# Completion semaphores of the first modulation-weight loads, and the waits on them in the tensor engine's row sums

A Trainium2 kernel in raw Bass, reviewed for correctness before it was run.

## The reference

~~~python
import jax, jax.numpy as jnp
from jax import lax
import numpy as np
D_MODEL = 1024
BATCH = 1
SEQ = 512
DEPTH = 2
GRID_W = 64
CTX_LEN = 256
HEAD_DIM = 64
N_MIXERS = 4
GROUP_HEADS = D_MODEL // (N_MIXERS * HEAD_DIM)
GROUP_WIDTH = GROUP_HEADS * HEAD_DIM
KV_HEADS = GROUP_HEADS // 2
KV_WIDTH = KV_HEADS * HEAD_DIM
Q_BLOCK = 128
WINDOW = 128
ROPE_THETA = 10000.0
GLA_DK = HEAD_DIM // 2
GLA_KW = GROUP_HEADS * GLA_DK
GLA_GATE_RANK = 16
GLA_GATE_TAU = 16.0
GLA_CHUNK = 64
MLSTM_CHUNK = 64
D_FF = 4 * D_MODEL
N_MOD = 6
EPS = 1e-6
NEG = -1e30
IN_SPLITS = (GROUP_WIDTH, KV_WIDTH, KV_WIDTH,
             GROUP_WIDTH, KV_WIDTH, KV_WIDTH,
             GLA_KW, GLA_KW, GROUP_WIDTH, GROUP_WIDTH, 2 * GLA_GATE_RANK,
             GROUP_WIDTH, GROUP_WIDTH, GROUP_WIDTH, GROUP_WIDTH,
             2 * GROUP_HEADS, 2 * GROUP_HEADS)
IN_WIDTH = sum(IN_SPLITS)
kernel_name = 'hybrid_parallel_heads_dit_block'
def rms_norm(x, g):
    xf = x.astype(jnp.float32)
    y = xf * lax.rsqrt(jnp.mean(xf * xf, axis=-1, keepdims=True) + EPS)
    return (y * g.astype(jnp.float32)).astype(x.dtype)
def heads(a, dim=HEAD_DIM):
    return a.reshape(a.shape[:-1] + (-1, dim))
def _flip(a):
    return jnp.flip(a, axis=1)
def _ident(a):
    return a
def axial_rope(n_tokens):
    rows = n_tokens // GRID_W
    row = jnp.repeat(jnp.arange(rows, dtype=jnp.float32), GRID_W)
    col = jnp.tile(jnp.arange(GRID_W, dtype=jnp.float32), rows)
    n_freq = HEAD_DIM // 4
    inv = ROPE_THETA ** (-jnp.arange(n_freq, dtype=jnp.float32) / n_freq)
    ang = jnp.concatenate([row[:, None] * inv, col[:, None] * inv], axis=-1)
    return jnp.cos(ang), jnp.sin(ang)
def apply_rope(x, cos, sin):
    xf = x.astype(jnp.float32)
    x1, x2 = xf[..., 0::2], xf[..., 1::2]
    c, s = cos[:, None, :], sin[:, None, :]
    y = jnp.stack([x1 * c - x2 * s, x1 * s + x2 * c], axis=-1).reshape(x.shape)
    return y.astype(x.dtype)
def context_attention(q, k, v, sink):
    B_, L, H, d = q.shape
    G = k.shape[2]
    R = H // G
    qg = q.reshape(B_, L, G, R, d)
    s = jnp.einsum('blgrd,bmgd->bgrlm', qg, k, preferred_element_type=jnp.float32) * d ** -0.5
    if sink is not None:
        s_sink = jnp.broadcast_to(sink.astype(jnp.float32).reshape(1, G, R, 1, 1), s.shape[:-1] + (1,))
        s = jnp.concatenate([s, s_sink], axis=-1)
    w = jax.nn.softmax(s, axis=-1)[..., :L]
    o = jnp.einsum('bgrlm,bmgd->blgrd', w.astype(v.dtype), v)
    return o.reshape(B_, L, H * d)
def global_block_attention(q, k, v, k_c, v_c):
    B_, S, H, d = q.shape
    G = k.shape[2]
    R = H // G
    nb = S // Q_BLOCK
    scale = d ** -0.5
    qb = q.reshape(B_, nb, Q_BLOCK, G, R, d).transpose(1, 0, 2, 3, 4, 5)
    def one_block(qi):
        s_lat = jnp.einsum('bqgrd,bkgd->bgrqk', qi, k, preferred_element_type=jnp.float32) * scale
        s_ctx = jnp.einsum('bqgrd,bcgd->bgrqc', qi, k_c, preferred_element_type=jnp.float32) * scale
        w = jax.nn.softmax(jnp.concatenate([s_lat, s_ctx], axis=-1), axis=-1).astype(v.dtype)
        return (jnp.einsum('bgrqk,bkgd->bqgrd', w[..., :S], v)
                + jnp.einsum('bgrqc,bcgd->bqgrd', w[..., S:], v_c))
    o = lax.map(one_block, qb)
    return o.transpose(1, 0, 2, 3, 4, 5).reshape(B_, S, H * d)
def window_block_attention(q, k, v, k_c, v_c, sink):
    B_, S, H, d = q.shape
    G = k.shape[2]
    R = H // G
    L = k_c.shape[1]
    nb = S // Q_BLOCK
    scale = d ** -0.5
    pad = ((0, 0), (Q_BLOCK, Q_BLOCK), (0, 0), (0, 0))
    kp = jnp.pad(k, pad).reshape(B_, nb + 2, Q_BLOCK, G, d)
    vp = jnp.pad(v, pad).reshape(B_, nb + 2, Q_BLOCK, G, d)
    kw = jnp.concatenate([kp[:, :-2], kp[:, 1:-1], kp[:, 2:]], axis=2)
    vw = jnp.concatenate([vp[:, :-2], vp[:, 1:-1], vp[:, 2:]], axis=2)
    qb = q.reshape(B_, nb, Q_BLOCK, G, R, d)
    s_win = jnp.einsum('bnqgrd,bnkgd->bngrqk', qb, kw, preferred_element_type=jnp.float32) * scale
    qpos = jnp.arange(nb)[:, None] * Q_BLOCK + jnp.arange(Q_BLOCK)[None, :]
    kpos = jnp.arange(nb)[:, None] * Q_BLOCK - Q_BLOCK + jnp.arange(3 * Q_BLOCK)[None, :]
    ok = ((jnp.abs(qpos[:, :, None] - kpos[:, None, :]) <= WINDOW)
          & (kpos >= 0)[:, None, :] & (kpos < S)[:, None, :])
    s_win = jnp.where(ok[None, :, None, None], s_win, NEG)
    s_ctx = jnp.einsum('bnqgrd,bcgd->bngrqc', qb, k_c, preferred_element_type=jnp.float32) * scale
    s_sink = jnp.broadcast_to(sink.astype(jnp.float32).reshape(1, 1, G, R, 1, 1), s_ctx.shape[:-1] + (1,))
    w = jax.nn.softmax(jnp.concatenate([s_win, s_ctx, s_sink], axis=-1), axis=-1).astype(v.dtype)
    K3 = 3 * Q_BLOCK
    o = (jnp.einsum('bngrqk,bnkgd->bnqgrd', w[..., :K3], vw)
         + jnp.einsum('bngrqc,bcgd->bnqgrd', w[..., K3:K3 + L], v_c))
    return o.reshape(B_, S, H * d)
def gla_scan(q, k, v, log_a, state):
    B_, T, H, _ = q.shape
    dv = v.shape[-1]
    nc = T // GLA_CHUNK
    tri = jnp.tril(jnp.ones((GLA_CHUNK, GLA_CHUNK), dtype=bool))
    def chunks(a):
        return a.astype(jnp.float32).reshape(B_, nc, GLA_CHUNK, H, a.shape[-1]).transpose(1, 0, 3, 2, 4)
    def step(S, inp):
        qc, kc, vc, la = inp
        b = jnp.cumsum(la, axis=2)
        rel = jnp.where(tri[:, :, None], b[:, :, :, None, :] - b[:, :, None, :, :], -jnp.inf)
        scores = jnp.einsum('bhtd,bhsd,bhtsd->bhts', qc, kc, jnp.exp(rel))
        o = (jnp.einsum('bhts,bhsv->bhtv', scores, vc)
             + jnp.einsum('bhtd,bhdv->bhtv', qc * jnp.exp(b), S))
        b_end = b[:, :, -1:, :]
        S = (jnp.exp(b_end[:, :, 0, :])[..., None] * S
             + jnp.einsum('bhsd,bhsv->bhdv', kc * jnp.exp(b_end - b), vc))
        return S, o
    S, o = lax.scan(step, state, (chunks(q), chunks(k), chunks(v), chunks(log_a)))
    return o.transpose(1, 0, 3, 2, 4).reshape(B_, T, H, dv), S
def mlstm_scan(q, k, v, i_pre, log_f, state):
    B_, T, H, _ = q.shape
    dv = v.shape[-1]
    nc = T // MLSTM_CHUNK
    tri = jnp.tril(jnp.ones((MLSTM_CHUNK, MLSTM_CHUNK), dtype=bool))
    def chunks4(a):
        return a.astype(jnp.float32).reshape(B_, nc, MLSTM_CHUNK, H, a.shape[-1]).transpose(1, 0, 3, 2, 4)
    def chunks3(a):
        return a.astype(jnp.float32).reshape(B_, nc, MLSTM_CHUNK, H).transpose(1, 0, 3, 2)
    def step(carry, inp):
        C, n, m = carry
        qc, kc, vc, ic, fc = inp
        F = jnp.cumsum(fc, axis=-1)
        logw = jnp.where(tri, F[..., :, None] - F[..., None, :] + ic[..., None, :], -jnp.inf)
        log_inter = F + m[..., None]
        m_t = jnp.maximum(log_inter, jnp.max(logw, axis=-1))
        w = jnp.exp(logw - m_t[..., None])
        w_inter = jnp.exp(log_inter - m_t)
        qk = jnp.einsum('bhtd,bhsd->bhts', qc, kc) * w
        num = (jnp.einsum('bhts,bhsv->bhtv', qk, vc)
               + w_inter[..., None] * jnp.einsum('bhtd,bhdv->bhtv', qc, C))
        den = jnp.sum(qk, axis=-1) + w_inter * jnp.einsum('bhtd,bhd->bht', qc, n)
        h = num / jnp.maximum(jnp.abs(den), jnp.exp(-m_t))[..., None]
        F_end = F[..., -1]
        log_end = F_end[..., None] - F + ic
        m_new = jnp.maximum(F_end + m, jnp.max(log_end, axis=-1))
        w_end = jnp.exp(log_end - m_new[..., None])
        decay = jnp.exp(F_end + m - m_new)
        C = decay[..., None, None] * C + jnp.einsum('bhs,bhsd,bhsv->bhdv', w_end, kc, vc)
        n = decay[..., None] * n + jnp.einsum('bhs,bhsd->bhd', w_end, kc)
        return (C, n, m_new), h
    state, h = lax.scan(step, state, (chunks4(q), chunks4(k), chunks4(v), chunks3(i_pre), chunks3(log_f)))
    return h.transpose(1, 0, 3, 2, 4).reshape(B_, T, H, dv), state
def mixer_global_gqa(z, zc, p, cos, sin, ctx_out):
    q = apply_rope(rms_norm(heads(z[0]), p['g_q_a']), cos, sin)
    k = apply_rope(rms_norm(heads(z[1]), p['g_k_a']), cos, sin)
    v = heads(z[2])
    k_c = rms_norm(heads(zc[1]), p['g_k_a'])
    v_c = heads(zc[2])
    o = global_block_attention(q, k, v, k_c, v_c)
    o_c = context_attention(rms_norm(heads(zc[0]), p['g_q_a']), k_c, v_c, None) if ctx_out else None
    return o, o_c
def mixer_window_gqa(z, zc, p, cos, sin, ctx_out):
    q = apply_rope(rms_norm(heads(z[0]), p['g_q_b']), cos, sin)
    k = apply_rope(rms_norm(heads(z[1]), p['g_k_b']), cos, sin)
    v = heads(z[2])
    k_c = rms_norm(heads(zc[1]), p['g_k_b'])
    v_c = heads(zc[2])
    o = window_block_attention(q, k, v, k_c, v_c, p['sink_b'])
    o_c = context_attention(rms_norm(heads(zc[0]), p['g_q_b']), k_c, v_c, p['sink_b']) if ctx_out else None
    return o, o_c
def mixer_gla(z, zc, p):
    def prep(parts):
        q, k, v, r, g = parts
        return (heads(q, GLA_DK) * GLA_DK ** -0.5, heads(k, GLA_DK), heads(v), heads(r), g)
    lat, ctx = prep(z), prep(zc)
    def log_decay(g, d):
        g_d = g[..., d * GLA_GATE_RANK:(d + 1) * GLA_GATE_RANK]
        pre = g_d @ p['w_gla_gate'][d] + p['b_gla_gate'][d]
        return heads(jax.nn.log_sigmoid(pre.astype(jnp.float32)) / GLA_GATE_TAU, GLA_DK)
    B_ = lat[0].shape[0]
    outs, outs_c = [], []
    for d in range(2):
        fl = _flip if d == 1 else _ident
        s0 = jnp.zeros((B_, GROUP_HEADS, GLA_DK, HEAD_DIM), jnp.float32)
        o_c, s_ctx = gla_scan(fl(ctx[0]), fl(ctx[1]), fl(ctx[2]), fl(log_decay(ctx[4], d)), s0)
        o_l, _ = gla_scan(fl(lat[0]), fl(lat[1]), fl(lat[2]), fl(log_decay(lat[4], d)), s_ctx)
        outs.append(fl(o_l))
        outs_c.append(fl(o_c))
    def finish(o, r):
        y = rms_norm(o, p['g_gla_out']) * jax.nn.silu(r.astype(jnp.float32))
        return y.reshape(y.shape[:2] + (GROUP_WIDTH,)).astype(r.dtype)
    return finish(outs[0] + outs[1], lat[3]), finish(outs_c[0] + outs_c[1], ctx[3])
def mixer_mlstm(z, zc, p):
    def prep(parts):
        q, k, v, o, i_pre, f_pre = parts
        return (heads(q), heads(k) * HEAD_DIM ** -0.5, heads(v), heads(o), i_pre, f_pre)
    lat, ctx = prep(z), prep(zc)
    def gates(parts, d):
        sl = slice(d * GROUP_HEADS, (d + 1) * GROUP_HEADS)
        ig = parts[4][..., sl].astype(jnp.float32) + p['b_mlstm_i'][d].astype(jnp.float32)
        lf = jax.nn.log_sigmoid(parts[5][..., sl].astype(jnp.float32) + p['b_mlstm_f'][d].astype(jnp.float32))
        return ig, lf
    B_ = lat[0].shape[0]
    outs, outs_c = [], []
    for d in range(2):
        fl = _flip if d == 1 else _ident
        st0 = (jnp.zeros((B_, GROUP_HEADS, HEAD_DIM, HEAD_DIM), jnp.float32),
               jnp.zeros((B_, GROUP_HEADS, HEAD_DIM), jnp.float32),
               jnp.zeros((B_, GROUP_HEADS), jnp.float32))
        ig_c, lf_c = gates(ctx, d)
        ig_l, lf_l = gates(lat, d)
        h_c, st_ctx = mlstm_scan(fl(ctx[0]), fl(ctx[1]), fl(ctx[2]), fl(ig_c), fl(lf_c), st0)
        h_l, _ = mlstm_scan(fl(lat[0]), fl(lat[1]), fl(lat[2]), fl(ig_l), fl(lf_l), st_ctx)
        outs.append(fl(h_l))
        outs_c.append(fl(h_c))
    def finish(h, o):
        y = jax.nn.sigmoid(o.astype(jnp.float32)) * rms_norm(h, p['g_mlstm_out'])
        return y.reshape(y.shape[:2] + (GROUP_WIDTH,)).astype(o.dtype)
    return finish(outs[0] + outs[1], lat[3]), finish(outs_c[0] + outs_c[1], ctx[3])
def squared_relu_mlp(h, w1, w2):
    return jnp.square(jax.nn.relu(h @ w1)) @ w2
def hybrid_layer(x, xc, mod, mod_c, p, cos, sin, ctx_out):
    sh1, sc1, ga1, sh2, sc2, ga2 = jnp.split(mod[:, None, :], N_MOD, axis=-1)
    sh1c, sc1c, ga1c, sh2c, sc2c, ga2c = jnp.split(mod_c, N_MOD, axis=-1)
    offs = np.cumsum(IN_SPLITS)[:-1].tolist()
    h = rms_norm(x, p['g_norm1']) * (1.0 + sc1) + sh1
    hc = rms_norm(xc, p['g_norm1']) * (1.0 + sc1c) + sh1c
    z = jnp.split(h @ p['w_in'], offs, axis=-1)
    zc = jnp.split(hc @ p['w_in'], offs, axis=-1)
    o_a, oc_a = mixer_global_gqa(z[0:3], zc[0:3], p, cos, sin, ctx_out)
    o_b, oc_b = mixer_window_gqa(z[3:6], zc[3:6], p, cos, sin, ctx_out)
    o_c, oc_c = mixer_gla(z[6:11], zc[6:11], p)
    o_d, oc_d = mixer_mlstm(z[11:17], zc[11:17], p)
    y = jnp.concatenate([o_a, o_b, o_c, o_d], axis=-1) @ p['w_out']
    x = x + ga1 * y
    x = x + ga2 * squared_relu_mlp(rms_norm(x, p['g_norm2']) * (1.0 + sc2) + sh2, p['w_mlp1'], p['w_mlp2'])
    if ctx_out:
        yc = jnp.concatenate([oc_a, oc_b, oc_c, oc_d], axis=-1) @ p['w_out']
        xc = xc + ga1c * yc
        xc = xc + ga2c * squared_relu_mlp(rms_norm(xc, p['g_norm2']) * (1.0 + sc2c) + sh2c, p['w_mlp1'], p['w_mlp2'])
    return x, xc
def setup_inputs(seed: int = 0) -> dict:
    key = jax.random.key(seed)
    ks = jax.random.split(key, 24)
    f32 = jnp.float32
    nrm = lambda k, shape, s: jax.random.normal(k, shape, f32) * s
    D = D_MODEL
    return {
        'x': nrm(ks[0], (BATCH, SEQ, D), 1.0),
        'c': nrm(ks[1], (BATCH, D), 1.0),
        'ctx': nrm(ks[2], (BATCH, CTX_LEN, D), 1.0),
        'c_ctx': nrm(ks[3], (D,), 1.0),
        'w_mod': nrm(ks[4], (DEPTH, D, N_MOD * D), 0.5 * D ** -0.5),
        'b_mod': nrm(ks[5], (DEPTH, N_MOD * D), 0.02),
        'g_norm1': 1.0 + nrm(ks[6], (DEPTH, D), 0.02),
        'g_norm2': 1.0 + nrm(ks[7], (DEPTH, D), 0.02),
        'w_in': nrm(ks[8], (DEPTH, D, IN_WIDTH), D ** -0.5),
        'g_q_a': 1.0 + nrm(ks[9], (DEPTH, HEAD_DIM), 0.02),
        'g_k_a': 1.0 + nrm(ks[10], (DEPTH, HEAD_DIM), 0.02),
        'g_q_b': 1.0 + nrm(ks[11], (DEPTH, HEAD_DIM), 0.02),
        'g_k_b': 1.0 + nrm(ks[12], (DEPTH, HEAD_DIM), 0.02),
        'sink_b': nrm(ks[13], (DEPTH, GROUP_HEADS), 0.5),
        'w_gla_gate': nrm(ks[14], (DEPTH, 2, GLA_GATE_RANK, GLA_KW), GLA_GATE_RANK ** -0.5),
        'b_gla_gate': nrm(ks[15], (DEPTH, 2, GLA_KW), 0.1),
        'g_gla_out': 1.0 + nrm(ks[16], (DEPTH, HEAD_DIM), 0.02),
        'b_mlstm_i': nrm(ks[17], (DEPTH, 2, GROUP_HEADS), 0.1),
        'b_mlstm_f': 3.0 + nrm(ks[18], (DEPTH, 2, GROUP_HEADS), 0.5),
        'g_mlstm_out': 1.0 + nrm(ks[19], (DEPTH, HEAD_DIM), 0.02),
        'w_out': nrm(ks[20], (DEPTH, D, D), D ** -0.5),
        'w_mlp1': nrm(ks[21], (DEPTH, D, D_FF), D ** -0.5),
        'w_mlp2': nrm(ks[22], (DEPTH, D_FF, D), D_FF ** -0.5),
    }
def reference(x, c, ctx, c_ctx, w_mod, b_mod, g_norm1, g_norm2, w_in, g_q_a, g_k_a, g_q_b, g_k_b, sink_b,
              w_gla_gate, b_gla_gate, g_gla_out, b_mlstm_i, b_mlstm_f, g_mlstm_out, w_out, w_mlp1, w_mlp2):
    cos, sin = axial_rope(x.shape[1])
    s_c = jax.nn.silu(c)
    s_cc = jax.nn.silu(c_ctx)
    xc = ctx
    for l in range(DEPTH):
        mod = s_c @ w_mod[l] + b_mod[l]
        mod_c = s_cc @ w_mod[l] + b_mod[l]
        p = {'g_norm1': g_norm1[l], 'g_norm2': g_norm2[l], 'w_in': w_in[l],
             'g_q_a': g_q_a[l], 'g_k_a': g_k_a[l], 'g_q_b': g_q_b[l], 'g_k_b': g_k_b[l], 'sink_b': sink_b[l],
             'w_gla_gate': w_gla_gate[l], 'b_gla_gate': b_gla_gate[l], 'g_gla_out': g_gla_out[l],
             'b_mlstm_i': b_mlstm_i[l], 'b_mlstm_f': b_mlstm_f[l], 'g_mlstm_out': g_mlstm_out[l],
             'w_out': w_out[l], 'w_mlp1': w_mlp1[l], 'w_mlp2': w_mlp2[l]}
        x, xc = hybrid_layer(x, xc, mod, mod_c, p, cos, sin, l < DEPTH - 1)
    return x
_drawn_inputs = setup_inputs
def setup_inputs(seed=0):
    import zlib
    import numpy as np
    out = dict(_drawn_inputs(seed))
    spreads = {}
    factors = {'g_norm1': 6.718,
     'g_norm2': 4.381,
     'g_q_a': 8.0,
     'g_k_a': 8.0,
     'g_q_b': 8.0,
     'g_k_b': 8.0,
     'sink_b': 8.0,
     'b_gla_gate': 8.0,
     'g_gla_out': 8.0,
     'b_mlstm_i': 64.0,
     'g_mlstm_out': 64.0}
    for name, (base, spread) in spreads.items():
        noise = np.random.default_rng([zlib.crc32(name.encode()), seed]).standard_normal(out[name].shape)
        drawn = base * np.exp(spread * noise) if base else spread * noise
        out[name] = __import__('jax').numpy.asarray(drawn.astype(out[name].dtype))
    for name, factor in factors.items():
        out[name] = (out[name] * factor).astype(out[name].dtype)
    return out
~~~

## The kernel before

This version passed the check below.

Parts that the change does not touch are left out, as marked.

~~~python
import numpy as np
import concourse.bass as bass
from concourse import mybir
F32 = mybir.dt.float32
F32R = mybir.dt.float32r
BF16 = mybir.dt.bfloat16
U8 = mybir.dt.uint8
ALU = mybir.AluOpType
ACT = mybir.ActivationFunctionType
AX_X = mybir.AxisListType.X
P = 128
D_MODEL = 1024
SEQ = 512
CTX = 256
T = SEQ + CTX
DEPTH = 2
GRID_W = 64
HD = 64
KD = D_MODEL // P
TILES = T // P
LAT_TILES = SEQ // P
GLA_DK = 32
GATE_RANK = 16
GLA_TAU = 16.0
ROPE_THETA = 10000.0
EPS = 1e-6
BIG = 1e30
N_MOD = 6
WC = 256
MOD_SLOTS = N_MOD * D_MODEL // WC
IN_SLOTS = 12
OUT_SLOTS = D_MODEL // WC
QUARTERS = 4
BLOCKS = 4
PROJ = IN_SLOTS + OUT_SLOTS
LAYER_SLOTS = PROJ + QUARTERS * 2 * BLOCKS
PHASES = 14
FIRST_MODS = 8
FEATS = 13
G_OF = (0, 0, 1, 2, 2, 3)
MOD_AT = ((0, 0), (0, 1), (1, 0), (2, 0), (2, 1), (3, 0), (3, 1), (4, 0))
IN_MODS = len(MOD_AT)
OUT_MODS = (8, 0)
Q_MODS = 2
Q_ROWS = 8
M_ROWS = Q_ROWS * (QUARTERS - 1)
ROW_SLOTS = (0, 2, 4, 5)
ROW_AT = (4, 8, 17, 21, 25, 29, 33, 37)
ROWS = M_ROWS + len(ROW_AT)
QW1 = 4
QW2 = 4
Y_PHASES = (1, 2, 5)
FRESH = (0, 1, 2)
PAST_SUMS = (1, 4, 5)
LAST_OF_X = {8: (0, 0), 11: (1, 1), 12: (0, 1), 13: (1, 0)}
PREP_AT = 41
OUT_PARTS = ((0, 4), (4, 7), (7, 8))
LOW_PARTS = 4
KEEP_PARTS = 3
FEAT_OF = {(0, 0): 6, (0, 1): 7, (1, 0): 12, (3, 0): 10, (3, 1): 11, (4, 0): 8, (4, 1): 9,
           (6, 0): 0, (6, 1): 1, (7, 0): 2, (7, 1): 3, (8, 0): 4, (8, 1): 5}
GROUPS = [(s, m) for s in range(IN_SLOTS) for m in range(2) if (s, m) != (1, 1)]
VC_SLOT, VD_SLOT, VAB_SLOT, R_SLOT = 2, 5, 9, 10
LEVELS_AT = 22
IN_BANK = (4, 5, 6, 7, 6)
GATE_U = 4
Q_FEATS = (0, 1, 3, 4, 6, 8, 9)
ORDER = ((4, 5, 0, 1, 2, 3), (5, 4, 3, 2, 1, 0))
LEVELS = (64, 32, 16, 8, 4, 2, 1)
C_IDENT, C_BLOCK, C_SWAP = 0, P, 2 * P
C_COS = 3 * P
C_SIN = C_COS + SEQ
C_SEL = C_SIN + SEQ
C_HM = C_SEL + 8
C_KEEP = C_HM + 8
C_LEVEL = C_KEEP
C_LEFT = C_LEVEL + 8 * P
C_RIGHT = C_LEFT + P
C_ALL = C_RIGHT + P
V_C = 0
V_CC = KD
V_L = 2 * KD
LV_BMOD, LV_G1, LV_G2, LV_GB = 0, 48, 56, 64
LV_GQK = 65
LV_BG = 69
LV = 71
V_ALL = V_L + LV
LV1_AT = KD
LV1 = LV1_AT + LV
class Tally:
    def __init__(self):
        self.n = 0
        self.term = None
    def add(self, k=1):
        self.n += k
        return self.at(0)
    def at(self, back):
        v = self.n + back
        return v if self.term is None else self.term + v
    def enter(self, i, per):
        self.start, self.per = self.n, per
        if i is not None:
            self.term = i * per
    def leave(self, times):
        assert self.n - self.start == self.per, (self.n, self.start, self.per)
        self.n = self.start + self.per * times
        self.term = None
def build(nc, x_in, ctx_in, w_big, w_mod, vecs, consts, gla_gate, rows, out):
    def place(name, off, shape, dt=F32):
# ... lines 110 to 117 left out
    RX = cur[0]
# ... lines 119 to 164 left out
    TB = T * 4
    RH = cur[0]
    RS = RH + KD * TB
    RU = RS + KD * TB
    RV = RU + 16 * TB
    END = RV + 6 * 260 * 4 + 6 * 256 * 4 + 6 * 512 * 4
# ... lines 171 to 175 left out
    SLOT = KD * WC * 4
# ... lines 177 to 179 left out
    cload = place("cload", RU, [C_ALL - C_KEEP])
    mod_b = place("mod_b", RU + SLOT, [KD, WC])
    vin = place("vin", RH, [P])
    vin1 = place("vin1", RH + P * 4, [P])
# ... lines 184 to 193 left out
    SPARE = RU + 15 * TB
# ... lines 195 to 204 left out
    HALF = T // 2
    OPB = 4 * HALF * 4
# ... lines 207 to 257 left out
    ps = nc.alloc_psum_tensor("ps", [P, 4096], F32)
    x_keep = nc.dram_tensor("x_keep", (P, KD * T), F32).ap()
    row_m = raw_m[:].rearrange("p k m -> p (k m)").rearrange("p (x k) -> p x k", x=2)
    cs_row = nc.dram_tensor("cs_row", (1, D_MODEL), F32).ap()
    row_w = raw[1][:].rearrange("p k m -> p (k m)")[:, 0:D_MODEL]
    row_c = raw[1][:].rearrange("p k m -> p (k m)")[:, D_MODEL:2 * D_MODEL]
    op_cache = nc.dram_tensor("op_cache", (7, 2, P, 4 * HALF), F32).ap()
# ... lines 265 to 270 left out
    S = {}
    def sem(name):
        if name not in S:
            S[name] = nc.alloc_semaphore(name)
# ... lines 275 to 281 left out
    def in_mod(l, s, m):
        return FIRST_MODS + MOD_AT.index((s, m)) if l == 0 and (s, m) in MOD_AT else None
    def out_mod(l, k):
        return FIRST_MODS + IN_MODS + k
    MLP_MODS = FIRST_MODS + IN_MODS + OUT_MODS[0]
    MODS_1 = MLP_MODS + QUARTERS * Q_MODS
# ... lines 288 to 297 left out
    def buf(P_):
        return P_ % 3 if P_ < 7 else (P_ + 1) % 3
    def slot_landed(j):
        return sem(f"slot_landed{j}")
    IN_BUF = (3, 2, 2)
    def x_spans(l, th):
# ... lines 304 to 331 left out
    N_W = MLP_1 + QUARTERS * (QW1 + QW2)
# ... lines 333 to 339 left out
    def slot_done(w):
        l = min(w // PROJ, 1)
        s_ = w - PROJ * l
        return l * (2 * PROJ - 1 + 2 * PHASES * QUARTERS) + 2 * (s_ + 1) - (1 if s_ >= 1 else 0)
    def n_q(l):
        return T if l < DEPTH - 1 else SEQ
    def token_tiles(l, s, m):
        if l == DEPTH - 1 and s >= R_SLOT:
            return 2 * m, 2
        return ((0, 4), (4, 2))[m]
    def group_of(s, m):
        return GROUPS.index((s, m))
    def evacuated(l, g):
        done = GROUPS[:g + 1]
        n_ft = sum(q in FEAT_OF for q in done)
        if GROUPS[g] in FEAT_OF:
            return sem("ft_ready"), FEATS * l + n_ft
        return sem("vt_ready"), 10 * l + len(done) - n_ft
    def halves(l):
        return [(0, 3), (3, 3 if l == 0 else 1)]
    def level_half(tile, l, li, hf):
        n = n_q(l)
        return tile[:, 0:n].rearrange("p (n w h) -> p n w h", w=2, h=LEVELS[li - 1])[:, :, hf, :]
    def level_ref(l, li, d):
        h = LEVELS[li - 1]
        at = level_half(bb[d], l, li, d)[:, :, h - 1 if d == 0 else 0]
        return bc(at, h)
    blk = nc.Block()
    with blk:
        @blk.sync
        def _(sp):
            sp.dma_start(vin[0:V_ALL, :], vecs[0:V_ALL, :]).then_inc(sem("c_landed"), 16)
            sp.dma_start(vin1[0:LV1, :], vecs[V_ALL:V_ALL + LV1, :]).then_inc(sem("c_landed"), 16)
            sp.dma_start(cst[:], consts[:, 0:C_KEEP]).then_inc(sem("c_landed"), 16)
            for j in range(TILES):
                src = x_in[cols(j), :] if j < LAT_TILES else ctx_in[cols(j - LAT_TILES), :]
                sp.dma_start(xin[j][:], src).then_inc(sem(f"tile_landed{j}"), 16)
            mods = Tally()
            los, sums, wts = Tally(), Tally(), Tally()
            def load_mod(idx, to=raw[1]):
                if mods.term is not None or mods.n > 0:
                    sp.wait_ge(sem("mod_summed"), mods.at(0))
                sp.dma_start(to[:], idx).then_inc(sem("mod_landed"), 16)
                mods.add()
            def load_w(idx, w):
                if w == PROJ:
                    sp.wait_ge(sem("mw_lo"), 2 * PHASES * (QUARTERS - 1) + 24)
                elif w == MLP_1 + 1:
                    sp.wait_ge(sem("row_done"), ROWS)
                elif w > MLP_1:
                    sp.wait_ge(sem("lo_ready"), wts.at(-1))
                elif w > 0:
                    sp.wait_ge(sem("lo_ready"), w)
                sp.dma_start(raw[raw_of(w)][:], idx).then_inc(landed(w)[0], 16)
                wts.add()
            def load_row(i):
                if i > M_ROWS:
                    sp.wait_ge(sem("row_done"), i)
                at = i % 2 * D_MODEL
                sp.dma_start(row_w, w_mod[MODS_1 + i // 2][:, at:at + D_MODEL]).then_inc(sem("row_landed"), 16)
            def load_block(name, i, part):
                b = ("11", "12", "21", "22").index(name)
                n = PROJ + part * BLOCKS + b
                if isinstance(i, int):
                    src = wslot(n + 2 * BLOCKS * i)
                else:
                    src = w_big[bass.ds(i[0] * (2 * BLOCKS) + n + 2 * BLOCKS * i[1], 1)].rearrange(
                        "o p (k m) -> p (o k) m", k=KD)
                sp.dma_start(mlp_raw[name][:], src).then_inc(tile_landed(name), 16)
            def wslot(n):
                return w_big[n].rearrange("p (k m) -> p k m", k=KD)
            def mslot(n):
                return w_mod[n].rearrange("p (k m) -> p k m", k=KD)
            load_w(wslot(0), 0)
            for i in range(FIRST_MODS // 2):
                for j in (i, FIRST_MODS // 2 + i):
                    sp.dma_start(first_mod[j][:], mslot(j)).then_inc(slot_landed(j), 16)
            load_mod(mslot(FIRST_MODS))
            load_w(wslot(1), 1)
            sp.wait_ge(sem("x_trans"), TILES)
            sp.dma_start(mod_b[:], mslot(FIRST_MODS + 1)).then_inc(sem("mod_landed"), 16)
            mods.add()
            sp.dma_start(cload[:], consts[:, C_KEEP:C_ALL]).then_inc(sem("masks_landed"), 16)
            sp.wait_ge(sem("cs_ready"), 1)
            sp.dma_start(cs_row.rearrange("o (k p) -> p (o k)", p=P), cs[:, :, 0],
                         allow_slow_non_contiguous=True).then_inc(sem("row_landed"), 16)
            for l in range(DEPTH):
                sp.dma_start(rowc[:], rows[l:l + 1, :].to_broadcast([P, rows.shape[1]])).then_inc(sem("lay_landed"), 16)
                sp.dma_start(wg[:], gla_gate[l]).then_inc(sem("lay_landed"), 16)
                w0, d0 = l * PROJ, l * LAYER_SLOTS
                for s in range(IN_SLOTS):
                    for m in range(2):
                        if in_mod(l, s + 1, m) is not None:
                            load_mod(mslot(in_mod(l, s + 1, m)))
                    load_w(wslot(d0 + s + 2), w0 + s + 2)
                    for i, q in enumerate(ROW_AT):
                        if l == 1 and i > 0 and (q - 1) // 4 == s:
                            load_row(M_ROWS + i)
                    if s == 0:
                        sp.wait_ge(sem("t_ready"), KD + 3 * KD * l)
                    if s < KEEP_PARTS:
                        ks = slice(s * KD // KEEP_PARTS, (s + 1) * KD // KEEP_PARTS)
                        sp.dma_start(x_keep.rearrange("p (k t) -> p k t", k=KD)[:, ks, :],
                                     xT[:, ks, :]).then_inc(sem("x_kept"), 16)
                if l == 0:
                    load_mod(mslot(out_mod(l, 0)))
                sp.wait_ge(sem("qk_ready"), 6 * (l + 1))
                sp.wait_ge(sem("x_kept"), 16 * KEEP_PARTS * (l + 1))
                sp.dma_start(xT[:], x_keep.rearrange("p (k t) -> p k t", k=KD)).then_inc(sem("x_back"), 16)
                load_w(wslot(d0 + IN_SLOTS + 2), w0 + IN_SLOTS + 2)
                if l == 0:
                    load_mod(mslot(out_mod(l, 1)))
                load_w(wslot(d0 + IN_SLOTS + 3), w0 + IN_SLOTS + 3)
                if l == DEPTH - 1:
                    load_w(wslot(d0 + PROJ), MLP_1)
                    load_w(wslot(d0 + PROJ + 1), MLP_1 + 1)
                    with sp.Fori(0, QUARTERS - 1) as i:
                        wts.enter(i, 8)
                        for s in range(2, QW1 + QW2 + 2):
                            load_w(w_big[bass.ds(i * 8 + (d0 + PROJ + s), 1)].rearrange("o p (k m) -> p (o k) m", k=KD),
                                   MLP_1 + s)
                    wts.leave(QUARTERS - 1)
                    for s in range(2, QW1 + QW2):
                        load_w(wslot(d0 + PROJ + 8 * (QUARTERS - 1) + s), MLP_1 + 8 * (QUARTERS - 1) + s)
                    continue
                sp.wait_ge(sem("big_done"), slot_done(w0 + IN_SLOTS))
                load_block("21", 0, 0)
                load_block("22", 0, 0)
                load_mod(mslot(out_mod(l, 2)))
                load_mod(mslot(out_mod(l, 3)))
                sp.wait_ge(sem("lo_ready"), PROJ)
                load_block("11", 0, 0)
                for k in range(4, OUT_MODS[0] - 1):
                    load_mod(mslot(out_mod(l, k)))
                sp.wait_ge(sem("d_ready"), 1)
                load_mod(mslot(out_mod(l, OUT_MODS[0] - 1)), raw_m)
                load_block("12", 0, 0)
                load_mod(mslot(MLP_MODS), raw_m)
                sp.wait_ge(sem("row_landed"), 16)
                sp.dma_start(row_cm[:], cs_row.to_broadcast([P, D_MODEL])).then_inc(sem("row_landed"), 16)
                bigs = Tally()
                bigs.n = slot_done(PROJ - 1)
                def mlp_loads(i, off, first, last):
                    def mod(j):
                        if i is None:
                            load_mod(mslot(MLP_MODS + Q_MODS * off + j), raw_m)
                        else:
                            load_mod(w_mod[bass.ds(i * Q_MODS + (MLP_MODS + Q_MODS * off + j), 1)]
                                     .rearrange("o p (k m) -> p (o k) m", k=KD), raw_m)
                    def block(name, ahead, part):
                        load_block(name, off + ahead if i is None else (i, off + ahead), part)
                    def op_store(P_):
                        sp.wait_ge(sem("op_lo"), 4 + P_)
                        for x, t in enumerate((op_hi, op_lo)):
                            sp.dma_start(op_cache[P_, x].rearrange("p (k t) -> p k t", k=4),
                                         t[buf(P_)][:].bitcast(F32)).then_inc(slot_landed(buf(P_)), 16)
                    def op_load(P_, ahead=0):
                        sp.wait_ge(sem("big_done"), bigs.at(2 * op_user_before(P_) + 2 + 2 * PHASES * ahead))
                        for x, t in enumerate((op_hi, op_lo)):
                            sp.dma_start(t[buf(P_)][:].bitcast(F32),
                                         op_cache[P_, x].rearrange("p (k t) -> p k t", k=4)).then_inc(slot_landed(buf(P_)), 16)
                    def row_pair(r, ahead=0):
                        n = MODS_1 + Q_ROWS // 2 * (off + ahead - 1) + r
                        if r > 0:
                            sp.wait_ge(sem("row_done"), rows_n.at(2 * r))
                        if i is None:
                            src = mslot(n)
                        else:
                            src = w_mod[bass.ds(i * (Q_ROWS // 2) + n, 1)].rearrange("o p (k m) -> p (o k) m", k=KD)
# ... lines 509 to 539 left out
                    if not last:
# ... lines 541 to 549 left out
                        op_load(1, 1)
                        sp.wait_ge(sem("mod_summed"), mods.at(0))
                        row_pair(0, 1)
                        op_load(2, 1)
# ... lines 554 to 558 left out
                rows_n = Tally()
                looped = [(sums, 16), (los, 2 * PHASES), (mods, Q_MODS), (bigs, 2 * PHASES), (rows_n, Q_ROWS)]
                mlp_loads(None, 0, True, False)
                with sp.Fori(0, QUARTERS - 2) as i:
# ... lines 563 to 658 left out
        def _(act):
# ... lines 660 to 664 left out
            def split_hi(w, i=None):
                if w >= N_W:
                    return
                land, n = landed(w)
                if i is not None:
                    act.wait_ge(land, i * 64 + n)
                    act.wait_ge(sem("big_done"), i * 16 + slot_done(w - 2))
# ... lines 672 to 746 left out
            def norm(l, which, n_t, x_total, split=None):
# ... lines 748 to 753 left out
                else:
                    rstd(slice(0, n_t), bank(4, 0, n_t))
                if split is not None:
                    split_hi(split)
                sh = modt[l][:].rearrange("p (m c) -> p m c", c=2)
# ... lines 759 to 1031 left out
            def mlp_quarter(l, n_t, first, last, norm_next=False):
                h = n_t // 2
                def high_a(P_):
# ... lines 1035 to 1037 left out
                    if first and 0 <= u < 7:
                        act.wait_ge(slot_landed(buf(u)), 16 + 32 * (u // 3 + 1))
                    t0 = 4 if first and part else 0
                    src_t = h_mlp if part != 1 else hid
# ... lines 1042 to 1103 left out
            for l in range(DEPTH):
# ... lines 1105 to 1151 left out
                def counted():
                    for t, per in looped:
                        if t is not own:
                            t.add(per)
                mlp_quarter(l, n_t, True, False)
# ... lines 1157 to 1169 left out
        def _(dve):
# ... lines 1171 to 1209 left out
            def mod_out(s, i=None, src=bank(6, 0, 4)):
                dve.wait_ge(sem("mod_used"), mod_n.at(FIRST_MODS + 1))
                mod_n.add()
                if i is None and s < MODS_L1:
                    a, b = modall[:, 4 * s:4 * s + 4], lvec(0, LV_BMOD + 2 * s, 2)
                elif i is None:
                    a, b = modall[:, 4 * s:4 * s + 4], vcol[1][:, 2 * (s - MODS_L1):2 * (s - MODS_L1) + 2]
                else:
# ... lines 1218 to 1221 left out
            def mod_copy(src=bank(7, 256, WC), ahead=1):
                dve.wait_ge(sem("mod_summed"), sum_n.at(ahead))
                dve.wait_ge(sem("mod_used"), sum_n.at(FIRST_MODS))
                v.tensor_copy(mod_part[:], src).then_inc(sem("mod_copied"), 1)
                sum_n.add()
            m_first = 2 * (MODS_1 - MOD_SLOTS)
            def row_sum(w, c_, m, i=None):
                at = 2 * (MOD_SLOTS * 2 + m)
                to = modall[:, at:at + 1] if i is None else modall[:, bass.ds(i * (2 * Q_ROWS) + at, 1)]
                v.scalar_tensor_tensor(w, w, 1.0, c_, ALU.mult, ALU.mult, accum_out=to).then_inc(sem("row_done"), 1)
            def row_bias(a, b):
# ... lines 1233 to 1261 left out
            def norm(l, which, n_t):
# ... lines 1263 to 1268 left out
                def first_gain(j):
                    dve.wait_ge(sem("mod_cols"), j + 1)
                    for m in (2 * j, FIRST_MODS + 2 * j):
                        ins = v.tensor_tensor(mt[:, m:m + 2, :], bank(6, 2 * m, 4).rearrange("p (m c) -> p m c", c=2),
                                              bc(lvec(0, LV_BMOD + m, 2), 2), ALU.add)
# ... lines 1274 to 1314 left out
            def in_proj(l):
                pending = None
                for s in range(IN_SLOTS):
                    for m in range(2):
                        q = 4 * s + 2 * m
                        if pending is not None and (s, m) in GROUPS:
                            mod_out(pending)
                            pending = None
                        if in_mod(l, s, m) is not None:
                            pending = in_mod(l, s, m)
                            if s == 0:
# ... lines 1326 to 1488 left out
            def mlstm_gates(l, part):
                gates = ft[12]
                R, F = slice(0, 36), slice(64, 100)
# ... lines 1492 to 1771 left out
            def t_sum(l, n_t, part, n, first):
# ... lines 1773 to 1775 left out
                if n != 2:
                    P_ = 7 * part + {1: 2, 3: 4, 4: 6}[n]
# ... lines 1778 to 1780 left out
                    if first and 0 <= u < 7:
                        dve.wait_ge(slot_landed(buf(u)), 16 + 32 * (u // 3 + 1))
                if n == 1:
                    if part:
# ... lines 1785 to 1824 left out
            def mlp_quarter(l, n_t, i, first, last, norm_next=False):
# ... lines 1826 to 1877 left out
                for P_ in range(PHASES):
# ... lines 1879 to 1894 left out
                    if P_ == 7:
                        t_sum(l, n_t, 1, 1, first)
                    if after is not None:
                        low_w(after, 0)
                    if 6 <= P_ < 13:
# ... lines 1900 to 1904 left out
                    if P_ == 7:
                        mod_copy(rows)
                    if after is not None:
                        low_w(after, 1)
                    if P_ == 6 or P_ == 13 and not last:
# ... lines 1910 to 1971 left out
                        t.leave(QUARTERS - 1)
                    plain_quarter(l, n_t)
                    continue
                norm_mlp(l, n_t)
                s1(0, 0)
                s1(0, 1)
                t_sum(l, n_t, 0, 1, True)
                low_w(2, 0)
                low_w(2, 1)
                t_sum(l, n_t, 0, 2, True)
                low_a(l, n_t, 2, True)
                xd.n = T_("xd").n
                plain = [(big, 2 * PHASES), (sums, 16), (los, 2 * PHASES), (his, 2 * PHASES), (ophi, 7), (tsum, 4), (hsq, 8),
                         (kept, 6), (xd, 14), (land, 32)]
                looped = plain + [(mod_n, Q_MODS), (sum_n, Q_MODS)]
                def counted():
                    for t, per in plain:
                        t.add(per)
                mlp_quarter(l, n_t, 0, True, False)
                counted()
                ophi.add(10), tsum.add(4)
                rowl = Tally()
                rowl.n = 32
                plain += [(rowl, 16 * Q_ROWS // 2)]
                looped += [(rowl, 16 * Q_ROWS // 2)]
                with dve.Fori(0, QUARTERS - 2) as i:
                    for t, per in looped:
                        t.enter(i, per)
                    mlp_quarter(l, n_t, i, False, False)
                    counted()
                for t, per in looped:
                    t.leave(QUARTERS - 2)
                mlp_quarter(l, n_t, QUARTERS - 1, False, True, norm_next=True)
                counted()
                T_("xd").n = xd.n
            dve.wait_ge(sem("x_trans"), TILES + 3)
            v.tensor_copy(xout[:, 2:4, 7 * P:8 * P], bank(3, 0, 2 * P).rearrange("p (j c) -> p j c", j=2)).then_inc(
                sem("out_last"), 1)
        @blk.tensor
        def _(pe):
            c = {}
            def T_(name):
                return c.setdefault(name, Tally())
            mm = nc.tensor.matmul
            stage_n = [0]
            def stage_end():
                pe.drain().then_inc(sem("stage_done"), 1)
                stage_n[0] += 3
                pe.wait_ge(sem("stage_done"), stage_n[0])
            pe.wait_ge(sem("c_landed"), 48)
            nc.tensor.transpose(bank(7, P, LV1), vin1[0:LV1, :], ident[0:LV1, 0:LV1])
            nc.tensor.transpose(bank(7, 0, V_ALL), vin[0:V_ALL, :], ident[0:V_ALL, 0:V_ALL]).then_inc(sem("v_trans"), 1)
            for j in range(TILES):
                pe.wait_ge(sem(f"tile_landed{j}"), 16)
                if j >= 2:
                    pe.wait_ge(sem("x_in"), j - 1)
                for k in range(KD):
                    ins = nc.tensor.transpose(pair(j, k * P, P), xin[j][:, k * P:(k + 1) * P], ident)
                ins.then_inc(sem("x_trans"), 1)
            mods, copies, wts = Tally(), Tally(), Tally()
            def mod_rows_of(at, w):
                for k in range(KD):
                    g = k % 4
                    ins = mm(ps[32 * g:32 * g + 32, at:at + WC], csw[:, k, :], w[:, k, :],
                             start=(k < 4), stop=(k >= KD - 4))
                return ins
            def first_rows(j):
                for x in range(2):
                    at = j + x * FIRST_MODS // 2
                    pe.wait_ge(slot_landed(at), 16)
                    mod_rows_of(7 * 512 + x * WC, first_mod[at]).then_inc(sem("mod_used"), 1)
            def first_columns(j):
                pe.wait_ge(sem("mod_rows_ready"), j + 1)
                for x in range(2):
                    for m in range(2):
                        at = 2 * (j + x * FIRST_MODS // 2) + m
                        ins = mm(bank(6, 2 * at, 2), mod_rows[:, (4 * (j % 2) + 2 * x + m) * P:(4 * (j % 2) + 2 * x + m + 1) * P],
                                 row2, start=True, stop=True)
                ins.then_inc(sem("mod_cols"), 1)
            def mod_rows_sum(at=7 * 512 + 256, src=raw[1]):
                pe.wait_ge(sem("mod_landed"), mods.at(1) * 16)
                mod_rows_of(at, src).then_inc(sem("mod_summed"), 1)
            def mod_columns(to=bank(6, 0, 4)):
                mods.add()
                pe.wait_ge(sem("mod_copied"), copies.add())
                pe.wait_ge(sem("mod_out"), mods_out.add())
                for m in range(2):
                    ins = mm(to[:, 2 * m:2 * m + 2], mod_part[:, m * P:(m + 1) * P], row2, start=True, stop=True)
                ins.then_inc(sem("mod_used"), 1)
            mods_out = Tally()
            def passes(r):
                return ((w_hi[r], 0), (w_hi[r], 1), (w_lo[r], 0))
            def feature_pair(g, r, mov, n_ts, ready, with_mods=False):
                for k in range(KD):
                    if with_mods and k == 0:
                        first_rows(2)
                    pe.wait_ge(ready[0], ready[1] + k + 1)
                    if with_mods and k in (2, 4):
                        first_columns(1 + k // 2)
                    if with_mods and k == 2:
                        first_rows(3)
                    elif with_mods and k == 6:
                        mod_rows_sum()
                    elif with_mods and k == 7:
                        pe.wait_ge(sem("mod_landed"), mods.at(2) * 16)
                        mod_rows_of(7 * 512, mod_b).then_inc(sem("mod_summed"), 1)
                    for m in range(2):
                        spans = [(0, SEQ)] + ([(SEQ, T)] if n_ts[m] == T else [])
                        for q, (w, hl) in enumerate(passes(r)):
                            for a, b in spans:
                                ins = mm(pair(g + m, a, b - a), w[:, k, m * P:(m + 1) * P], mov[hl][:, k, a:b],
                                         start=(k == 0 and q == 0), stop=(k == KD - 1 and q == 2))
                        if k == KD - 1:
                            ins.then_inc(sem("big_done"), 1)
            def feature_group(g, r, m, mov, n_t, ready=None, step=None):
                spans = [(0, SEQ)] + ([(SEQ, T)] if n_t == T else [])
                for k in range(KD):
                    if ready is not None:
                        pe.wait_ge(ready[0], ready[1] + k + 1)
                    for q, (w, hl) in enumerate(passes(r)):
                        for a, b in spans:
                            ins = mm(pair(g, a, b - a), w[:, k, m * P:(m + 1) * P], mov[hl][:, k, a:b],
                                     start=(k == 0 and q == 0), stop=(k == KD - 1 and q == 2))
                    if k == KD - 1:
                        ins.then_inc(sem("big_done"), 1)
                    if step is not None and k == KD // 2 - 1:
                        gla_step(step[0], step[1])
                if step is not None:
                    gla_step(step[0], step[1] + 1)
            def norm_sum(n_t, acc=tmp[2], n=KD - 1):
                pe.wait_ge(sem("acc_added"), T_("acc").add(n))
                all_ones = ones[:, 0:1].to_broadcast([P, P])
                ins = mm(bank(4), all_ones, acc[:, 0:SEQ], start=True, stop=True)
                if n_t == T:
                    ins = mm(bank(5, 0, CTX), all_ones, acc[:, SEQ:T], start=True, stop=True)
                ins.then_inc(sem("ms_ready"), 1)
            def gate_columns(l, q):
                if q == 0:
                    pe.wait_ge(sem("r_ready"), 3 * (l + 1))
                    pe.wait_ge(sem("snap_ready"), 5 * l + 2)
                else:
                    pe.wait_ge(sem("col_ready"), 2 * l + 1)
                for j in range(TILES):
                    ins = nc.tensor.transpose(bank(4, j * P, P), (r1, r2)[q][:, cols(j)], ident)
                if q == 1:
                    for d in range(2):
                        for p_ in range(2):
                            for hf in range(2):
                                h = 4 * d + 2 * p_ + hf
                                a = 5 * 512 + 256 + (2 * d + p_) * TILES
                                ins = mm(ps[64 * hf:64 * hf + 64, a:a + TILES], sel[:, h:h + 1].to_broadcast([P, 64]),
                                         dec[:], start=True, stop=True)
                ins.then_inc(sem("r_trans"), 1)
            def gla_step(l, q):
                if q in (8, 9):
                    d = q - 8
                    if d == 0:
                        pe.wait_ge(sem("ft_ready"), FEATS * l + 3)
                        pe.wait_ge(sem("lay_landed"), 32 * (l + 1))
                    else:
                        pe.wait_ge(sem("pre_ready"), 2 * l + 1)
                    mm(bank(4), wg[:, d, :], ft[12][:, 0:SEQ], start=True, stop=True)
                    mm(bank(5, 0, CTX), wg[:, d, :], ft[12][:, SEQ:T], start=True, stop=True)\
                        .then_inc(sem("pre_done"), 1)
                elif q in (16, 17):
                    d = q - 16
                    pe.wait_ge(sem("kdec_ready"), 2 * l + d + 1)
                    if d == 0:
                        pe.wait_ge(sem("pre_ready"), 2 * (l + 1))
                    else:
                        pe.wait_ge(sem("ktc_ready"), 2 * l + 1)
                    for j in range(TILES):
                        ins = nc.tensor.transpose(bank(4, j * P, P), ex[:, d, cols(j)], ident)
                    ins.then_inc(sem("kt_done"), 1)
                elif q in (18, 19):
                    if q == 18:
                        pe.wait_ge(sem("ktc_ready"), 2 * (l + 1))
                        pe.wait_ge(sem("vt_ready"), 10 * l + 2)
                    elif l == 0:
                        pe.wait_ge(sem("mod_out"), 1 + IN_MODS)
                    inflows(2 * (q - 18))
                    inflows(2 * (q - 18) + 1)
                elif q in (20, 21):
                    if q == 21:
                        pe.wait_ge(sem("snap_ready"), 5 * l + 3)
# ... lines 2157 to 2222 left out
            def in_proj(l):
                h0 = T_("h").n
                pending = False
                for s in range(IN_SLOTS):
                    r = wts.n % 2
                    for m in range(2):
                        if (s, m) not in GROUPS:
                            continue
                        g = group_of(s, m)
                        has_mod = in_mod(l, s, m) is not None
                        if pending:
                            mod_columns()
# ... lines 2235 to 2495 left out
            def product(P_, n_t, first):
# ... lines 2497 to 2500 left out
                w3 = ((w_hi[r], 0), (w_hi[r], 1), (w_lo[r], 0))
                def term(g, k):
                    for q, (w, hl) in enumerate(w3):
                        ins = mm(bank(base + g, 0, h), wide(w)[:, k, g * P:(g + 1) * P], ops[hl][:, k, 0:h],
# ... lines 2505 to 2507 left out
                for c_ in range(2):
# ... lines 2509 to 2521 left out
                    if P_ == 0 and first:
                        for k in range(4):
                            pe.wait_ge(sem("op_lo"), oplo.at(k + 1))
                            for g in (2 * c_, 2 * c_ + 1):
                                ins = term(g, k)
                    else:
                        if first or P_ >= 7:
                            pe.wait_ge(sem("op_lo"), oplo.at(4 + P_ if first else P_ - 6))
                        else:
                            pe.wait_ge(slot_landed(ra), opl[ra].at(32 * (P_ // 3 + 1)))
                        for g in (2 * c_, 2 * c_ + 1):
                            for k in range(4):
                                ins = term(g, k)
                    ins.then_inc(sem("big_done"), 1)
                    if first and (P_, c_) == (0, 0):
# ... lines 2537 to 2555 left out
            for l in range(DEPTH):
# ... lines 2557 to 2591 left out
                plain += [(opl[r], 32 * IN_BUF[r]) for r in range(3)]
                looped = plain + [(mods, Q_MODS), (mods_out, Q_MODS), (copies, Q_MODS)]
                def counted():
                    for t, per in plain:
# ... lines 2596 to 2676 left out
def kernel(**inputs):
# ... lines 2678 to 2680 left out
    cols_ = _in_columns()
    slots, mods, vrows, gate, row_list = [], [], [a["c"][0].reshape(KD, P), a["c_ctx"].reshape(KD, P)], [], []
    for l in range(DEPTH):
        mods.append(_slots(a["w_mod"][l]) if l == 0 else _mod_slots(a["w_mod"][l]))
        w_in = np.zeros((D_MODEL, len(cols_)), a["w_in"].dtype)
        w_in[:, cols_ >= 0] = a["w_in"][l][:, cols_[cols_ >= 0]]
# ... lines 2687 to 2698 left out
        vrows += [np.tile(a[n][l], 2)[None] for n in ("g_q_a", "g_k_a", "g_q_b", "g_k_b")]
# ... lines 2700 to 2704 left out
        row_list.append(np.concatenate([a["sink_b"][l], np.tile(a["g_gla_out"][l], 4), np.tile(a["g_mlstm_out"][l], 4)]))
    arrays = {
        "x_in": a["x"][0], "ctx_in": a["ctx"][0], "w_big": np.concatenate(slots), "w_modl": np.concatenate(mods),
        "vecs": np.concatenate(vrows), "consts": _constants(), "gla_gate": np.stack(gate), "rows": np.stack(row_list),
    }
    nc = _bacc.Bacc("TRN2", target_bir_lowering=False, num_devices=1)
    args = [nc.dram_tensor(n, v.shape, F32, kind="ExternalInput").ap() for n, v in arrays.items()]
    out = nc.dram_tensor("out", (SEQ, D_MODEL), F32, kind="ExternalOutput").ap()
# ... lines 2713 to 2716 left out
~~~

## The change

Two modulation slots, one in `raw[1]` and one in `mod_b`, are loaded before the first input projection, and both used to count on `mod_landed`. The change moves the `mod_b` load to `slot_landed(FIRST_MODS - 1)`, whose earlier load sits ahead of it on the same queue, and the tensor engine waits there for 32. `mod_landed` then counts only loads made by `load_mod`, one at a time, so every later wait on it drops by one load.

~~~diff
--- before.py
+++ after.py
@@ -416,9 +416,9 @@
                     sp.dma_start(first_mod[j][:], mslot(j)).then_inc(slot_landed(j), 16)
             load_mod(mslot(FIRST_MODS))
             load_w(wslot(1), 1)
             sp.wait_ge(sem("x_trans"), TILES)
-            sp.dma_start(mod_b[:], mslot(FIRST_MODS + 1)).then_inc(sem("mod_landed"), 16)
+            sp.dma_start(mod_b[:], mslot(FIRST_MODS + 1)).then_inc(slot_landed(FIRST_MODS - 1), 16)
             mods.add()
             sp.dma_start(cload[:], consts[:, C_KEEP:C_ALL]).then_inc(sem("masks_landed"), 16)
             sp.wait_ge(sem("cs_ready"), 1)
             sp.dma_start(cs_row.rearrange("o (k p) -> p (o k)", p=P), cs[:, :, 0],
@@ -2048,9 +2048,10 @@
                         ins = mm(bank(6, 2 * at, 2), mod_rows[:, (4 * (j % 2) + 2 * x + m) * P:(4 * (j % 2) + 2 * x + m + 1) * P],
                                  row2, start=True, stop=True)
                 ins.then_inc(sem("mod_cols"), 1)
             def mod_rows_sum(at=7 * 512 + 256, src=raw[1]):
-                pe.wait_ge(sem("mod_landed"), mods.at(1) * 16)
+                first = mods.term is None and mods.n == 0
+                pe.wait_ge(sem("mod_landed"), mods.at(1 if first else 0) * 16)
                 mod_rows_of(at, src).then_inc(sem("mod_summed"), 1)
             def mod_columns(to=bank(6, 0, 4)):
                 mods.add()
                 pe.wait_ge(sem("mod_copied"), copies.add())
@@ -2072,9 +2073,9 @@
                         first_rows(3)
                     elif with_mods and k == 6:
                         mod_rows_sum()
                     elif with_mods and k == 7:
-                        pe.wait_ge(sem("mod_landed"), mods.at(2) * 16)
+                        pe.wait_ge(slot_landed(FIRST_MODS - 1), 32)
                         mod_rows_of(7 * 512, mod_b).then_inc(sem("mod_summed"), 1)
                     for m in range(2):
                         spans = [(0, SEQ)] + ([(SEQ, T)] if n_ts[m] == T else [])
                         for q, (w, hl) in enumerate(passes(r)):
~~~

## The check

The check is the build for the chip, then a run in the instruction-level simulator with its race detector on. The run must end, and the outputs must be finite and agree with the reference within bounds. The ways it can end:

A. it passes
B. a data race: two accesses to the same memory (SBUF, PSUM or DRAM) that nothing orders, a PSUM bank conflict among them
C. a semaphore race: a wait that different increments can meet, or an increment or clear that is not ordered with a wait and can change what the wait sees
D. deadlock or hang: instructions wait on each other for ever, whether the build finds the cycle, the simulator stops, or the run times out
E. NaN or inf turns up in an output or on the way
F. wrong values: finite, but they differ from the reference by more than the check allows
G. a read of memory that was never written or still holds another tile's data, or an access out of bounds
H. the build refuses the kernel: no space, an operand or instruction that the hardware rules do not allow, or a check of the builder such as low-precision accumulation
I. the chip stops the program with an error

## The review, before the run

**Counts on `mod_landed`.** SP issues slot 8 through `load_mod`, so `mod_landed` reaches 16. It issues slot 9 into `mod_b`, which now goes elsewhere. From slot 10 on, `load_mod` adds 16 each. Numbering the loads i = 0, 1, 2, …, load 0 ends at 16, load 1 is not counted, and load i ≥ 2 ends at 16·i.

On the tensor engine, `mods` advances only in `mod_columns`.
- The first `mod_rows_sum` has `mods.n == 0` and waits `mods.at(1) * 16` = 16, which is right.
- The `mod_b` sum waits on the other semaphore.
- Later calls wait `mods.at(0) * 16`. The old wait was (n+1)·16, and load i was then the (i+1)-th increment.
- Each `load_mod` after the first waits `mod_summed` at the full count of earlier loads. An old n above i would therefore have hung, and an n below i would have read the buffer during its load. The old version passed, so n = i at each call.
- The new wait is then 16·i, exactly what load i brings: 32 for slot 10, 48 for slot 11.

**Loops.** `enter` sets `term`, and `at(0)` becomes `term + n`. Each trip adds `Q_MODS` on both sides, so the offset of one load stays constant. `first` needs `mods.term is None and mods.n == 0`, which holds only before the first `mod_columns`. No loop trip can take that branch.

**SP side.** `mods.add()` still follows the `mod_b` load. The next `load_mod` still waits `mod_summed` ≥ 2, and both sums still increment `mod_summed`. Slot 10 cannot overwrite `raw[1]` early.

**Counts on `slot_landed(7)`.** `first_mod[7]` brings 16 and `mod_b` brings 32. `first_rows(3)` handles `at` = 3 and 7 and waits 16. The k == 7 step waits 32, after `first_rows(3)` at k == 2. The `mod_b` load stands behind `lo_ready` ≥ 1 and `x_trans` ≥ `TILES`, neither of which needs the projection, so there is no cycle.

**Other users of `slot_landed`.** The operand cache uses `slot_landed(buf(P_))`, with `buf` in 0..2. Its thresholds of `16 + 32 * …` never touch index 7.

**Place of least trust.** The wait of 16 in `first_rows(3)` runs while two loads may be in flight on `slot_landed(7)`. SP does not wait for `first_mod[7]` before it issues `mod_b`; `x_trans` says nothing about it. The Trainium skill's DMA page says that two DMAs in flight on one semaphore can fill each other's count, and that one queue does not order completions. On silicon, this wait could pass early.

The old code had the same shape. Slot 8 and `mod_b` were two SP loads on `mod_landed`, of equal size, with no wait on the first landing, and the tensor engine waited for 16 and then 32. The check accepted that. The new pair is also two SP loads of the same shape in issue order, now with a further load between them. Slot 8's own wait is clean because slot 10 waits for its sum.

**Memory.** `mod_b` is still written after `x_trans` ≥ `TILES` and read after its full count. `raw[1]` is read after slot 8's own 16. PSUM addresses, start/stop flags and operands are untouched: `7 * 512` for `mod_b` and `7 * 512 + 256` for slot 8.

**Numerics and build.** There is no arithmetic change, no new allocation and no new semaphore name.

**Remaining doubt.** A wait on `mod_landed` in the parts left out would now be 16 too high and would hang. Nothing shown suggests one, since `mod_landed` is waited on only in the two tensor-engine places that the change edits.

Chances: A 82%, B 3%, C 8%, D 4%, E 0.5%, F 1%, G 0.5%, H 0.5%, I 0.5%.

Forecast: A.

## The result

The version failed with a semaphore race.

~~~text
SemaphoreRace: PE (I-6717) waits for semaphore $115 slot_landed7 >= 16, which can be met by SP (I-227) (incremented it to 16) and also by SP (I-232) (incremented it to 32): on hardware the wait may pass after either.
~~~

## The repair

A later version passed the same check. Against the failing version:

~~~diff
--- before.py
+++ after.py
@@ -411,19 +411,19 @@
             def mslot(n):
                 return w_mod[n].rearrange("p (k m) -> p k m", k=KD)
             load_w(wslot(0), 0)
             for i in range(FIRST_MODS // 2):
                 for j in (i, FIRST_MODS // 2 + i):
                     sp.dma_start(first_mod[j][:], mslot(j)).then_inc(slot_landed(j), 16)
             load_mod(mslot(FIRST_MODS))
             load_w(wslot(1), 1)
             sp.wait_ge(sem("x_trans"), TILES)
-            sp.dma_start(mod_b[:], mslot(FIRST_MODS + 1)).then_inc(slot_landed(FIRST_MODS - 1), 16)
+            sp.dma_start(mod_b[:], mslot(FIRST_MODS + 1)).then_inc(sem(f"tile_landed{TILES - 1}"), 16)
             mods.add()
             sp.dma_start(cload[:], consts[:, C_KEEP:C_ALL]).then_inc(sem("masks_landed"), 16)
             sp.wait_ge(sem("cs_ready"), 1)
             sp.dma_start(cs_row.rearrange("o (k p) -> p (o k)", p=P), cs[:, :, 0],
                          allow_slow_non_contiguous=True).then_inc(sem("row_landed"), 16)
             for l in range(DEPTH):
                 sp.dma_start(rowc[:], rows[l:l + 1, :].to_broadcast([P, rows.shape[1]])).then_inc(sem("lay_landed"), 16)
                 sp.dma_start(wg[:], gla_gate[l]).then_inc(sem("lay_landed"), 16)
                 w0, d0 = l * PROJ, l * LAYER_SLOTS
@@ -2068,19 +2068,19 @@
                         first_rows(2)
                     pe.wait_ge(ready[0], ready[1] + k + 1)
                     if with_mods and k in (2, 4):
                         first_columns(1 + k // 2)
                     if with_mods and k == 2:
                         first_rows(3)
                     elif with_mods and k == 6:
                         mod_rows_sum()
                     elif with_mods and k == 7:
-                        pe.wait_ge(slot_landed(FIRST_MODS - 1), 32)
+                        pe.wait_ge(sem(f"tile_landed{TILES - 1}"), 32)
                         mod_rows_of(7 * 512, mod_b).then_inc(sem("mod_summed"), 1)
                     for m in range(2):
                         spans = [(0, SEQ)] + ([(SEQ, T)] if n_ts[m] == T else [])
                         for q, (w, hl) in enumerate(passes(r)):
                             for a, b in spans:
                                 ins = mm(pair(g + m, a, b - a), w[:, k, m * P:(m + 1) * P], mov[hl][:, k, a:b],
                                          start=(k == 0 and q == 0), stop=(k == KD - 1 and q == 2))
                         if k == KD - 1:
                             ins.then_inc(sem("big_done"), 1)
~~~

## Which parts matter

Each of these was run through the same check:

- only the part of the repair at lines 420 to 420 (from `sp.dma_start(mod_b[:], mslot(FIRST_MODS + 1)).then_inc(slot_landed(FIR`) of the failing version: deadlocked ("DeadlockException: Deadlock detected! / simulate(): machine quiescent with 54 timeline(s) still parked — deadlock: /   core 0 I-1150: parked on SemWait { wait: SyncWait { sync_type: semaphore, id: 128, ant_name: Some("big_done"), wait_mode: sem_ge_imm, wait_value: Some(1), wait_reg: None }, receive_overhead_ns: 8 }")
- only the part of the repair at lines 2077 to 2077 (from `pe.wait_ge(slot_landed(FIRST_MODS - 1), 32)`) of the failing version: failed with a semaphore race, as before

## Why

The fault is that two loads count on one semaphore while a lower wait on it is still to come. `slot_landed(FIRST_MODS - 1)` is `slot_landed7`. The start-up loop loads `first_mod[j]` in the order 0, 4, 1, 5, 2, 6, 3, 7, so `first_mod[7]` is the last of them and raises the semaphore to 16. The change then gave the `mod_b` load the same semaphore:

`sp.dma_start(mod_b[:], mslot(FIRST_MODS + 1)).then_inc(slot_landed(FIRST_MODS - 1), 16)`

That raises it to 32. These two loads fit the tool's I-227 and I-232, since between them SP issues the slot 8 load, a wait on `lo_ready`, the load of weight slot 1 and the wait on `x_trans`.

The waiter is `pe.wait_ge(slot_landed(at), 16)` in `first_rows(3)`, where `at` is 3 and then 7. It runs at k == 2 of `feature_pair` with `with_mods`, after the transposes of all six input tiles. SP issues `mod_b` once `sp.wait_ge(sem("x_trans"), TILES)` passes. The tensor engine meets that condition before it reaches `first_rows(3)`. So nothing makes SP wait until the tensor engine has passed its wait for 16, and nothing makes SP wait for `first_mod[7]` to land. Either increment can meet the wait, which is what the message says.

The repair moves `mod_b` to `tile_landed{TILES - 1}`, that is `tile_landed5`, and the wait for 32 with it. Here the order is real:
- The load of `xin[5]` raises the semaphore to 16.
- The tensor engine waits for that 16 before the transposes of tile 5.
- Those transposes raise `x_trans` to 6.
- SP waits for 6 before it issues `mod_b`.

The second increment therefore cannot begin until the first wait has passed. This is a cure and not a silencing.

The runs of parts agree. With only the load's line repaired, no semaphore race is reported, but the wait for 32 on `slot_landed7` now sees only 16. In code order that wait stands at k == 7 of `feature_pair`, before the matmul that carries `ins.then_inc(sem("big_done"), 1)` at k == KD - 1. The tensor engine stays at the wait, and a waiter for `big_done` ≥ 1 parks, as the message shows. With only the wait's line repaired, both loads still count on `slot_landed7` and the race returns. So the load's line removes the race, and the wait's line must follow it to keep the counts matched.

The edit to `mod_rows_sum` has nothing to do with the failure. The repaired version keeps it and passes.

One thing is not settled. The version before had slot 8 and `mod_b` both on `mod_landed`, with waits for 16 and then 32, and it passed. In the lines shown, nothing holds that `mod_b` load back until the wait for 16 has passed either: the waits on `lo_ready` and `x_trans` stand between the two loads, but `x_trans` reaches `TILES` before the tensor engine comes to that wait. Either left-out lines order them or the detector treats the case differently; the evidence does not say which.

## On a chip

It could do harm: the Trainium skill's DMA page says that two DMAs in flight on one semaphore can fill each other's count, so a wait for 16 may pass while part of the earlier load is still missing. By the code, the tensor engine could then multiply with stale parts of `first_mod[7]`, giving wrong modulation values. No run on a chip is shown, so how often it would happen is open.

## The review in hindsight

The review found the very place. It named "The wait of 16 in `first_rows(3)` runs while two loads may be in flight on `slot_landed(7)`" and saw that `x_trans` says nothing about `first_mod[7]`. It still forecast A and gave C only 8%.

The step that went wrong is the inference from "The old code had the same shape" and "The check accepted that" to a pass for the new pair. It took the earlier pass as a licence for a different semaphore, without finding any line that orders either pair. An unexplained pass of one pair orders nothing for another.

The lines shown were enough to see that the new pair is not ordered with the wait for 16. `first_rows(3)` comes after the transposes of all six tiles in the tensor engine's code, so the `x_trans` wait on SP can pass first. No later wait on SP stands before the `mod_b` load. The review had the contrast in hand: it called slot 8's wait clean because slot 10 waits for its sum, and the new pair has no such link.

Its arithmetic for `mod_landed` and the loops agrees with the repaired version, which keeps that edit and passes.

## What to carry to other kernels

When a load is moved to a semaphore that already has a user, list every lower wait on that semaphore. For each one, look for a line that keeps the new load from being issued until the wait has passed or the load it counts has landed; either is enough. Issue order on one queue is not such a line; a chain from the wait through the waiter's later work back to the issuing engine is. If an existing pair seems to have the same hazard and passes unexplained, that does not clear a new pair.
